# A change to a kernel

A Trainium2 kernel in Tile. Each change is traced through the code before it is run; then its result is given, and at the end why.

## The reference

~~~python
import jax, jax.numpy as jnp
from jax import lax
import numpy as np
D_MODEL = 2048
BATCH = 1
SEQ = 512
DEPTH = 1
D_MIX = D_MODEL
GM_WIDTH = D_MIX // 2
LRU_WIDTH = D_MIX - GM_WIDTH
CHUNK = 128
GM_HEADS = 8
GM_HEAD_DIM = GM_WIDTH // GM_HEADS
LRU_HEADS = 8
LRU_BLOCK = LRU_WIDTH // LRU_HEADS
LRU_CONV = 4
LRU_C = 8.0
FFN_MULT = 3
D_FF = FFN_MULT * D_MODEL
FFN_CONV = 3
IN_COLS = 2 * GM_WIDTH + 2 * LRU_WIDTH
RMS_EPS = 1e-6
LN_EPS = 1e-5
kernel_name = "hymba_style_gmlp_rglru_convffn"
def _rmsnorm(x, g):
    xf = x.astype(jnp.float32)
    y = xf * lax.rsqrt(jnp.mean(xf * xf, axis=-1, keepdims=True) + RMS_EPS)
    return (y * g.astype(jnp.float32)).astype(x.dtype)
def _layernorm(x, g, b):
    xf = x.astype(jnp.float32)
    mu = jnp.mean(xf, axis=-1, keepdims=True)
    xc = xf - mu
    y = xc * lax.rsqrt(jnp.mean(xc * xc, axis=-1, keepdims=True) + LN_EPS)
    return (y * g.astype(jnp.float32) + b.astype(jnp.float32)).astype(x.dtype)
def _causal_dwconv(x, w, b):
    k_width = w.shape[0]
    s = x.shape[1]
    xp = jnp.pad(x, ((0, 0), (k_width - 1, 0), (0, 0)))
    y = b
    for k in range(k_width):
        y = y + xp[:, k:k + s] * w[k]
    return y
def _spatial_gating(z, v_g, v_b, ws, bs):
    u, v = jnp.split(z, 2, axis=-1)
    v = _layernorm(v, v_g, v_b)
    bsz, s, _ = v.shape
    vc = v.reshape(bsz, s // CHUNK, CHUNK, GM_HEADS, GM_HEAD_DIM)
    mask = jnp.tril(jnp.ones((CHUNK, CHUNK), dtype=bool))
    w = jnp.where(mask[None], ws, jnp.zeros((), ws.dtype))
    mixed = jnp.einsum('hts,bcshd->bcthd', w, vc) + bs.T[None, None, :, :, None]
    return u * mixed.reshape(bsz, s, GM_WIDTH)
def _lru_combine(left, right):
    a1, b1 = left
    a2, b2 = right
    return a1 * a2, a2 * b1 + b2
def _rg_lru(x, wa, ba, wx, bx, lam):
    bsz, s, w = x.shape
    xh = x.reshape(bsz, s, LRU_HEADS, LRU_BLOCK)
    r = jax.nn.sigmoid(jnp.einsum('bshi,hij->bshj', xh, wa) + ba).reshape(bsz, s, w)
    i = jax.nn.sigmoid(jnp.einsum('bshi,hij->bshj', xh, wx) + bx).reshape(bsz, s, w)
    log_a = -LRU_C * r.astype(jnp.float32) * jax.nn.softplus(-lam.astype(jnp.float32))
    a = jnp.exp(log_a)
    mult = jnp.sqrt(-jnp.expm1(2.0 * log_a))
    b = mult * (i * x).astype(jnp.float32)
    _, h = lax.associative_scan(_lru_combine, (a, b), axis=1)
    return h.astype(x.dtype)
def setup_inputs(seed: int = 0) -> dict:
    key = jax.random.key(seed)
    ks = jax.random.split(key, 24)
    f32 = jnp.float32
    L = DEPTH
    def nrm(k, shape, scale):
        return jax.random.normal(k, shape, f32) * scale
    x = jax.random.normal(ks[0], (BATCH, SEQ, D_MODEL), f32)
    norm1_g = 1.0 + nrm(ks[1], (L, D_MODEL), 0.05)
    w_in = nrm(ks[2], (L, D_MODEL, IN_COLS), D_MODEL ** -0.5)
    gm_v_g = 1.0 + nrm(ks[3], (L, GM_WIDTH), 0.05)
    gm_v_b = nrm(ks[4], (L, GM_WIDTH), 0.02)
    gm_ws = nrm(ks[5], (L, GM_HEADS, CHUNK, CHUNK), CHUNK ** -0.5)
    gm_bs = 1.0 + nrm(ks[6], (L, GM_HEADS, CHUNK), 0.1)
    lru_conv_w = nrm(ks[7], (L, LRU_CONV, LRU_WIDTH), LRU_CONV ** -0.5)
    lru_conv_b = nrm(ks[8], (L, LRU_WIDTH), 0.02)
    lru_wa = nrm(ks[9], (L, LRU_HEADS, LRU_BLOCK, LRU_BLOCK), LRU_BLOCK ** -0.5)
    lru_ba = nrm(ks[10], (L, LRU_HEADS, LRU_BLOCK), 0.02)
    lru_wx = nrm(ks[11], (L, LRU_HEADS, LRU_BLOCK, LRU_BLOCK), LRU_BLOCK ** -0.5)
    lru_bx = nrm(ks[12], (L, LRU_HEADS, LRU_BLOCK), 0.02)
    a_c = jax.random.uniform(ks[13], (L, LRU_WIDTH), f32, 0.9, 0.999)
    a_base = a_c ** (1.0 / LRU_C)
    lru_lambda = jnp.log(a_base) - jnp.log1p(-a_base)
    gm_out_g = 1.0 + nrm(ks[14], (L, GM_WIDTH), 0.05)
    lru_out_g = 1.0 + nrm(ks[15], (L, LRU_WIDTH), 0.05)
    w_out = nrm(ks[16], (L, D_MIX, D_MODEL), D_MIX ** -0.5)
    norm2_g = 1.0 + nrm(ks[17], (L, D_MODEL), 0.05)
    ffn_w_up = nrm(ks[18], (L, D_MODEL, 2 * D_FF), D_MODEL ** -0.5)
    ffn_conv_w = nrm(ks[19], (L, FFN_CONV, 2 * D_FF), FFN_CONV ** -0.5)
    ffn_conv_b = nrm(ks[20], (L, 2 * D_FF), 0.02)
    ffn_w_down = nrm(ks[21], (L, D_FF, D_MODEL), D_FF ** -0.5)
    final_g = 1.0 + nrm(ks[22], (D_MODEL,), 0.05)
    return {
        "x": x, "norm1_g": norm1_g, "w_in": w_in,
        "gm_v_g": gm_v_g, "gm_v_b": gm_v_b, "gm_ws": gm_ws, "gm_bs": gm_bs,
        "lru_conv_w": lru_conv_w, "lru_conv_b": lru_conv_b,
        "lru_wa": lru_wa, "lru_ba": lru_ba, "lru_wx": lru_wx, "lru_bx": lru_bx,
        "lru_lambda": lru_lambda, "gm_out_g": gm_out_g, "lru_out_g": lru_out_g,
        "w_out": w_out, "norm2_g": norm2_g, "ffn_w_up": ffn_w_up,
        "ffn_conv_w": ffn_conv_w, "ffn_conv_b": ffn_conv_b, "ffn_w_down": ffn_w_down,
        "final_g": final_g,
    }
def reference(x, norm1_g, w_in, gm_v_g, gm_v_b, gm_ws, gm_bs, lru_conv_w, lru_conv_b,
              lru_wa, lru_ba, lru_wx, lru_bx, lru_lambda, gm_out_g, lru_out_g, w_out,
              norm2_g, ffn_w_up, ffn_conv_w, ffn_conv_b, ffn_w_down, final_g):
    for l in range(DEPTH):
        h = _rmsnorm(x, norm1_g[l])
        p = jnp.einsum('bsd,de->bse', h, w_in[l])
        z_gm = p[..., :2 * GM_WIDTH]
        g_lru = p[..., 2 * GM_WIDTH:2 * GM_WIDTH + LRU_WIDTH]
        x_lru = p[..., 2 * GM_WIDTH + LRU_WIDTH:]
        y_gm = _spatial_gating(jax.nn.gelu(z_gm), gm_v_g[l], gm_v_b[l], gm_ws[l], gm_bs[l])
        xr = _causal_dwconv(x_lru, lru_conv_w[l], lru_conv_b[l])
        y_lru = _rg_lru(xr, lru_wa[l], lru_ba[l], lru_wx[l], lru_bx[l], lru_lambda[l])
        y_lru = y_lru * jax.nn.gelu(g_lru)
        y = jnp.concatenate([_rmsnorm(y_gm, gm_out_g[l]), _rmsnorm(y_lru, lru_out_g[l])], axis=-1)
        x = x + jnp.einsum('bse,ed->bsd', y, w_out[l])
        h = _rmsnorm(x, norm2_g[l])
        up = jnp.einsum('bsd,df->bsf', h, ffn_w_up[l])
        up = _causal_dwconv(up, ffn_conv_w[l], ffn_conv_b[l])
        gate, val = jnp.split(up, 2, axis=-1)
        x = x + jnp.einsum('bsf,fd->bsd', jax.nn.gelu(gate) * val, ffn_w_down[l])
    return _rmsnorm(x, final_g)
_drawn_inputs = setup_inputs
def setup_inputs(seed=0):
    import zlib
    import numpy as np
    out = dict(_drawn_inputs(seed))
    spreads = {}
    factors = {'gm_v_g': 3.986, 'gm_v_b': 23.824, 'lru_ba': 24.114, 'lru_bx': 8.0, 'ffn_conv_b': 4.751}
    for name, (base, spread) in spreads.items():
        noise = np.random.default_rng([zlib.crc32(name.encode()), seed]).standard_normal(out[name].shape)
        drawn = base * np.exp(spread * noise) if base else spread * noise
        out[name] = __import__('jax').numpy.asarray(drawn.astype(out[name].dtype))
    for name, factor in factors.items():
        out[name] = (out[name] * factor).astype(out[name].dtype)
    return out
~~~

## The kernel

This version passes the check below.

~~~python
from contextlib import ExitStack
import concourse.bass as bass
import concourse.tile as tile
from concourse import mybir
from concourse._compat import with_exitstack
from concourse.masks import make_identity
F32 = mybir.dt.float32
F32R = mybir.dt.float32r
I32 = mybir.dt.int32
AF = mybir.ActivationFunctionType
ALU = mybir.AluOpType
P = 128
S = 512
D = 2048
KT = D // P
NS = S // P
NH = 8
RMS_EPS = 1e-6
LN_EPS = 1e-5
LOG2E = 1.4426950408889634
LN2_HI = 0.693359375
LN2_LO = -2.12194440e-4
V_N1 = 0
V_CW = V_N1 + 16
V_CB = V_CW + 32
V_BA = V_CB + 8
V_BX = V_BA + 8
V_LAM = V_BX + 8
V_GG = V_LAM + 8
V_LG = V_GG + 8
V_N2 = V_LG + 8
V_FW = V_N2 + 16
V_FB = V_FW + 288
V_END = V_FB + 96
B_U, B_V, B_G, B_X = 0, 2, 4, 6
NG = 12
AHEAD = 600
@with_exitstack
def hybrid_block(ctx: ExitStack, tc: tile.TileContext, x, xT, w_in, w_out, w_up, w_dn, wab, wsT, vec, bs, vgb, fg, out):
    nc = tc.nc
    const = ctx.enter_context(tc.tile_pool(name="const", bufs=1))
    wp = ctx.enter_context(tc.tile_pool(name="wp", bufs=2))
    tp = ctx.enter_context(tc.tile_pool(name="tp", bufs=2))
    rp = ctx.enter_context(tc.tile_pool(name="rp", bufs=4))
    pp = ctx.enter_context(tc.tile_pool(name="pp", bufs=8, space=bass.MemoryType.PSUM))
    def pool(name, side):
        return tc.alloc_tile_pool(name=name, bufs=1, side=side, reuse_waits="tile")
    def bank():
        return pp.tile([P, S], F32, name="ps", tag="ps")
    def tmp(name, n=S):
        return tp.tile([P, S + 4], F32, name=name, tag="t", bufs=15)[:, 0:n]
    vc = const.tile([P, V_END], F32, name="vc")
    with tc.high_priority(offset=2000):
        nc.scalar.dma_start(vc[:, 0:V_CW], vec[:, 0:V_CW])
    zeros = tmp("zeros")
    nc.vector.memset(zeros, 0.0)
    warm = bank()
    for _ in range(3):
        nc.tensor.matmul(warm, lhsT=zeros[:, 0:P], rhs=zeros, start=True, stop=True)
    table = const.tile([P, 1], F32, name="table")
    nc.scalar.activation(table, zeros[:, 0:1], AF.Gelu_apprx_tanh)
    ident = const.tile([P, P], F32, name="ident")
    make_identity(nc, ident)
    ones = const.tile([P, 1], F32, name="ones")
    nc.gpsimd.memset(ones, 1.0)
    def col(at):
        return vc[:, at:at + 1]
    def split(h, l, src):
        nc.scalar.copy(h, src)
        nc.vector.tensor_tensor(l, src, h.bitcast(F32), ALU.subtract)
    def split_scaled(h, l, src, g):
        nc.scalar.activation(h, src, AF.Identity, scale=g)
        nc.vector.scalar_tensor_tensor(l, src, g, h.bitcast(F32), ALU.mult, ALU.subtract)
    def wchunk(src, with_row=None):
        parts = []
        with tc.high_priority(offset=AHEAD):
            raw = wp.tile([P, 4, 512], F32, name="wraw", tag="wraw", bufs=2)
            srcv = src.rearrange("p (a b) -> p a b", a=4)
            if with_row is None:
                nc.sync.dma_start(raw, srcv)
            for i in range(2):
                h = wp.tile([P, 2, 512], F32R, name="wh", tag="wh", bufs=3)
                l = wp.tile([P, 2, 512], F32R, name="wl", tag="wl", bufs=3)
                if with_row is None:
                    split(h, l, raw[:, 2 * i:2 * i + 2])
                else:
                    for kk in range(2):
                        nc.sync.dma_start(raw[:, 2 * i + kk], srcv[:, 2 * i + kk])
                        with_row(2 * i + kk)
                        split(h[:, kk], l[:, kk], raw[:, 2 * i + kk])
                parts.append((h, l))
        return parts
    def mm3(ps, a, b, start, stop):
        ah, al = a
        bh, bl = b
        nc.tensor.matmul(ps, lhsT=ah, rhs=bh, start=start, stop=False)
        nc.tensor.matmul(ps, lhsT=ah, rhs=bl, start=False, stop=False)
        nc.tensor.matmul(ps, lhsT=al, rhs=bh, start=False, stop=stop)
    def sl(pair, *idx):
        return tuple(t[idx] for t in pair)
    def cols(pair, i):
        return tuple(t[:, i * P:(i + 1) * P] for t in pair)
    def project(w, block, act, channel_major, between=None, with_row=None):
        ps = [bank() for _ in range(4)]
        for kc in range(4):
            parts = wchunk(w[block, kc], with_row and (lambda kk: with_row(kc * 4 + kk)))
            for i, wt in enumerate(parts):
                for kk in range(2):
                    k = kc * 4 + i * 2 + kk
                    for j in range(4):
                        if channel_major:
                            a, b = sl(wt, slice(None), kk, slice(j * P, (j + 1) * P)), act[k]
                        else:
                            a, b = cols(act[k], j), sl(wt, slice(None), kk, slice(None))
                        mm3(ps[j], a, b, k == 0, k == KT - 1)
            if between is not None:
                between(kc)
        return ps
    def add_square(acc, y, first):
        if first:
            nc.scalar.activation(acc, y, AF.Square)
        else:
            sq = tmp("sq")
            nc.scalar.activation(sq, y, AF.Square)
            nc.vector.tensor_tensor(acc, acc, sq, ALU.add)
    def rsqrt(dst, v):
        n = v.shape[-1]
        y = tp.tile([P, n], F32, name="rs_y", tag="rs_y")
        t = tp.tile([P, n], F32, name="rs_t", tag="rs_t")
        p = tp.tile([P, n], F32, name="rs_p", tag="rs_p")
        nc.vector.tensor_scalar(t.bitcast(I32), v.bitcast(I32), 1, None, ALU.logical_shift_right)
        nc.vector.tensor_scalar(y.bitcast(I32), t.bitcast(I32), -1.0, float(0x5F3759DF), ALU.mult, ALU.add)
        nc.vector.scalar_tensor_tensor(t, y, -0.5, y, ALU.mult, ALU.mult)
        nc.vector.tensor_tensor(t, t, v, ALU.mult)
        nc.vector.scalar_tensor_tensor(y, t, 1.5, y, ALU.add, ALU.mult)
        nc.vector.tensor_tensor(t, y, y, ALU.mult)
        nc.vector.tensor_tensor(t, t, v, ALU.mult)
        nc.vector.tensor_scalar(p, t, 0.375, -1.25, ALU.mult, ALU.add)
        nc.vector.tensor_tensor(t, t, p, ALU.mult)
        nc.vector.scalar_tensor_tensor(dst, t, 1.875, y, ALU.add, ALU.mult)
    def rms_rstd(dst, sums, width, n):
        m = sums.shape[-1]
        v = tp.tile([P, n], F32, name="rms_v", tag="rms_v")
        if m > 1:
            nc.vector.tensor_reduce(v, sums, mybir.AxisListType.X, ALU.add)
            sums = v
        else:
            sums = sums[:, :, 0]
        nc.vector.tensor_scalar(v, sums, 1.0 / width, RMS_EPS, ALU.mult, ALU.add)
        rsqrt(dst, v)
    def along_free(dst, r):
        ps = bank()
        for st in range(NS):
            b = tp.tile([P, P], F32, name="rb", tag="rb")
            nc.vector.tensor_copy(b, r[:, st:st + 1].to_broadcast([P, P]))
            nc.tensor.transpose(ps[:, st * P:(st + 1) * P], b, ident)
        nc.vector.tensor_copy(dst, ps)
    yl = pool("yl", "left")
    yraw = yl.tile([P, NH, S], F32, name="yraw")
    xp = pool("xp", "left")
    xg = []
    def load_xg(k):
        xt = tmp("xt")
        nc.sync.dma_start(xt, xT[:, k])
        pair = tuple(xp.tile([P, S], F32R, name=f"xg{n}", tag=f"xg{n}", bufs=KT) for n in "hl")
        split_scaled(*pair, xt, col(V_N1 + k))
        xg.append(pair)
    ss1 = const.tile([P, NS, 4], F32, name="ss1")
    rstd1 = const.tile([P, NS], F32, name="rstd1")
    rstd1b = const.tile([P, S], F32, name="rstdb", tag="rstdb")
    xv = x.rearrange("(st p) d -> st p d", p=P)
    rows = []
    def norm1(kc):
        if kc == 1:
            with tc.high_priority(offset=100):
                nc.sync.dma_start(vc[:, V_CW:V_END], vec[:, V_CW:V_END])
                for st in range(NS):
                    rows.append(rp.tile([P, D], F32, name="xs1", tag="r"))
                    nc.sync.dma_start(rows[st], xv[st])
        elif kc == 2:
            for st in range(NS):
                for i in range(4):
                    nc.scalar.activation(tmp("sq"), rows[st][:, i * 512:(i + 1) * 512], AF.Square, accum_out=ss1[:, st, i:i + 1])
            rms_rstd(rstd1, ss1, D, NS)
        elif kc == 3:
            along_free(rstd1b, rstd1)
    px0 = project(w_in, B_X, xg, True, norm1, load_xg)
    hb = const.tile([P, 16], F32, name="hb")
    nc.vector.tensor_scalar(hb, vc[:, V_BA:V_BA + 16], 0.5, None, ALU.mult)
    def small(name):
        return const.tile([P, NH], F32, name=name)
    lam = vc[:, V_LAM:V_LAM + 8]
    nl, nx, nr, ne, c2 = small("nl"), small("nx"), small("nr"), small("ne"), small("c2")
    nc.vector.tensor_scalar(nl, lam, -1.0, 0.0, ALU.mult, ALU.max)
    nc.vector.tensor_scalar(nx, lam, -1.0, None, ALU.mult)
    nc.vector.tensor_tensor(nx, nx, lam, ALU.min)
    nc.vector.tensor_scalar(nx, nx, -87.0, None, ALU.max)
    nc.vector.tensor_scalar(ne, nx, LOG2E, 12582912.0, ALU.mult, ALU.add)
    nc.vector.tensor_scalar(ne, ne, 12582912.0, None, ALU.subtract)
    nc.vector.scalar_tensor_tensor(nr, ne, -LN2_HI, nx, ALU.mult, ALU.add)
    nc.vector.scalar_tensor_tensor(nr, ne, -LN2_LO, nr, ALU.mult, ALU.add)
    nc.vector.tensor_scalar(c2, nr, 1.0 / 5040, None, ALU.mult)
    for f in (720, 120, 24, 6, 2, 1):
        nc.vector.scalar_tensor_tensor(c2, c2, 1.0 / f, nr, ALU.add, ALU.mult)
    nc.vector.tensor_scalar(nx.bitcast(I32), ne, 127.0, 8388608.0, ALU.add, ALU.mult)
    nc.vector.scalar_tensor_tensor(ne, c2, 1.0, nx, ALU.add, ALU.mult)
    nc.vector.tensor_scalar(nr, ne, 2.0, None, ALU.add)
    nc.vector.reciprocal(nr, nr)
    nc.vector.tensor_tensor(nr, ne, nr, ALU.mult)
    nc.vector.tensor_tensor(nx, nr, nr, ALU.mult)
    nc.vector.tensor_scalar(c2, nx, 1.0 / 15, None, ALU.mult)
    for f in (13, 11, 9, 7, 5, 3):
        nc.vector.scalar_tensor_tensor(c2, c2, 1.0 / f, nx, ALU.add, ALU.mult)
    nc.vector.scalar_tensor_tensor(c2, c2, 1.0, nr, ALU.add, ALU.mult)
    nc.vector.scalar_tensor_tensor(c2, c2, 2.0, nl, ALU.mult, ALU.add)
    nc.vector.tensor_scalar(c2, c2, 2.0, None, ALU.mult)
    def padded(ps, scale, pad):
        t = tmp("pad", S + 4)
        nc.gpsimd.memset(t[:, 0:pad], 0.0)
        nc.vector.tensor_tensor(t[:, pad:pad + S], ps, scale, ALU.mult)
        return t
    def taps(dst, t, width, at, step, bias):
        nc.scalar.activation(dst, t[:, width - 1:width - 1 + S], AF.Identity, bias=bias, scale=col(at + (width - 1) * step))
        for i in range(width - 2, -1, -1):
            nc.vector.scalar_tensor_tensor(dst, t[:, i:i + S], col(at + i * step), dst, ALU.mult, ALU.add)
    def lru_in(ps, half):
        xr4 = rp.tile([P, 4, S], F32, name="xr4", tag="r")
        rows = [padded(ps[j], rstd1b, 3) for j in range(4)]
        for j in range(4):
            e = half * 4 + j
            taps(xr4[:, j], rows[j], 4, V_CW + e, 8, col(V_CB + e))
        return xr4
    def lru_gate(xr4, t4, half, j):
        e = half * 4 + j
        gates = []
        with tc.high_priority(offset=300):
            raw = tmp("graw", 2 * P).rearrange("p (a b) -> p a b", a=2)
            nc.gpsimd.dma_start(raw, wab[e])
            ga = tuple(xp.tile([P, 2, P], F32R, name=f"ga{n}", tag=f"ga{n}", bufs=2) for n in "hl")
            split(*ga, raw)
        pair = tuple(yl.tile([P, S], F32R, name=f"xr{n}", tag=f"xr{n}", bufs=2) for n in "hl")
        split(*pair, xr4[:, j])
        for n in range(2):
            ps = bank()
            mm3(ps, sl(ga, slice(None), n, slice(None)), pair, True, True)
            t = tmp("gate")
            nc.scalar.activation(t, ps, AF.Tanh, bias=hb[:, n * 8 + e:n * 8 + e + 1], scale=0.5)
            gates.append(t)
        nc.scalar.activation(t4[:, j], gates[0], AF.Tanh, bias=c2[:, e:e + 1], scale=c2[:, e:e + 1])
        nc.vector.scalar_tensor_tensor(xr4[:, j], gates[1], 1.0, xr4[:, j], ALU.add, ALU.mult)
    sqs = const.tile([P, S], F32, name="sqs")
    def lru_scan(ix4, t4, half):
        s4 = rp.tile([P, 4, S], F32, name="s4", tag="r")
        nc.scalar.activation(s4, t4, AF.Sqrt)
        for j in range(4):
            t, s, b = t4[:, j], s4[:, j], ix4[:, j]
            nc.vector.tensor_scalar(s, s, 1e-18, None, ALU.max)
            q = tmp("q")
            nc.vector.reciprocal(q, s)
            nc.vector.tensor_tensor(q, q, t, ALU.mult)
            nc.vector.tensor_tensor(q, q, s, ALU.add)
            nc.vector.tensor_tensor(b, b, q, ALU.mult)
            nc.vector.tensor_scalar(q, t, 1.0, None, ALU.add)
            nc.vector.reciprocal(s, q)
            nc.vector.scalar_tensor_tensor(b, b, 0.5, s, ALU.mult, ALU.mult)
            nc.vector.scalar_tensor_tensor(t, t, 1.0, s, ALU.subtract, ALU.mult, reverse0=True)
            nc.vector.tensor_tensor_scan(s, t, b, 0.0, ALU.mult, ALU.add)
        return s4
    def lru_out(h4, gl, half):
        for j in range(4):
            e = half * 4 + j
            y = yraw[:, e]
            nc.vector.tensor_tensor(y, h4[:, j], gl[j], ALU.mult)
            add_square(sqs, y, e == 0)
    def gelu_gate(ps):
        gl = []
        for j in range(4):
            g = tmp("g")
            nc.vector.tensor_tensor(g, ps[j], rstd1b, ALU.mult)
            nc.scalar.activation(g, g, AF.Gelu_apprx_tanh)
            gl.append(g)
        return gl
    def gates_of(xr4, half):
        t4 = rp.tile([P, 4, S], F32, name="t4", tag="r")
        return t4, lambda kc: lru_gate(xr4, t4, half, kc)
    xr0 = lru_in(px0, 0)
    t0, step = gates_of(xr0, 0)
    px1 = project(w_in, B_X + 1, xg, True, step)
    xr1 = lru_in(px1, 1)
    h0 = lru_scan(xr0, t0, 0)
    gl0 = gelu_gate(project(w_in, B_G, xg, True))
    lru_out(h0, gl0, 0)
    t1, step = gates_of(xr1, 1)
    gl1 = gelu_gate(project(w_in, B_G + 1, xg, True, step))
    h1 = lru_scan(xr1, t1, 1)
    lru_out(h1, gl1, 1)
    def gelu_rows(b):
        ps = project(w_in, b, xg, False)
        t = rp.tile([P, NS, S], F32, name="uv", tag="r")
        for st in range(NS):
            nc.scalar.activation(t[:, st], ps[st], AF.Gelu_apprx_tanh, scale=rstd1[:, st:st + 1])
        return t
    vv = [gelu_rows(B_V + i) for i in range(2)]
    bn = const.tile([P, NS, 2, 6], F32, name="bn")
    mv = const.tile([P, NS, 2], F32, name="mv")
    rv = const.tile([P, NS], F32, name="rv")
    vvar = const.tile([P, NS], F32, name="vvar")
    for st in range(NS):
        for i in range(2):
            nc.vector.bn_stats(bn[:, st, i], vv[i][:, st])
        nc.vector.bn_aggr(mv[:, st], bn[:, st].rearrange("p a b -> p (a b)"))
    nc.vector.tensor_scalar(vvar, mv[:, :, 1], LN_EPS, None, ALU.add)
    rsqrt(rv, vvar)
    vgb_t = [[tmp("vgb") for _ in range(2)] for _ in range(2)]
    for a in range(2):
        for i in range(2):
            nc.gpsimd.dma_start(vgb_t[a][i], vgb[a:a + 1, i * 512:(i + 1) * 512].broadcast_to([P, 512]))
    for i in range(2):
        for st in range(NS):
            t = vv[i][:, st]
            nc.vector.tensor_scalar(t, t, mv[:, st, 0:1], rv[:, st:st + 1], ALU.subtract, ALU.mult)
            nc.vector.tensor_tensor(t, t, vgb_t[0][i], ALU.mult)
            nc.vector.tensor_tensor(t, t, vgb_t[1][i], ALU.add)
    uu = []
    for i in range(2):
        ps = project(w_in, B_U + i, xg, True)
        t = rp.tile([P, 4, S], F32, name="uu", tag="r")
        for j in range(4):
            nc.vector.tensor_tensor(t[:, j], ps[j], rstd1b, ALU.mult)
            nc.scalar.activation(t[:, j], t[:, j], AF.Gelu_apprx_tanh)
        uu.append(t)
    xp.release()
    yg = pool("yg", "right")
    ygm = [tuple(yg.tile([P, S], F32R, name=f"ygm{n}", tag=f"ygm{n}", bufs=NH) for n in "hl") for _ in range(NH)]
    vp = pool("vp", "right")
    sqg = vp.tile([P, S], F32, name="sqg")
    ylru = []
    for e in range(NH):
        if e < 2:
            pair = tuple(yl.tile([P, S], F32R, name=f"xr{n}", tag=f"xr{n}", bufs=2) for n in "hl")
        else:
            pair = tuple(vp.tile([P, S], F32R, name=f"ylru{n}", tag=f"ylru{n}", bufs=NH - 2) for n in "hl")
        split_scaled(*pair, yraw[:, e], col(V_LG + e))
        ylru.append(pair)
    ws = vp.tile([P, NH, P], F32, name="ws")
    nc.gpsimd.dma_start(ws, wsT.rearrange("p (h t) -> p h t", h=NH))
    nc.gpsimd.affine_select(ws, ws, pattern=[[0, NH], [1, P]], compare_op=ALU.is_ge, fill=0.0, base=0, channel_multiplier=-1)
    bsb = vp.tile([P, NH, P], F32, name="bsb")
    nc.gpsimd.dma_start(bsb.rearrange("p h t -> p (h t)"), bs.broadcast_to([P, NH * P]))
    x2 = [None] * 4
    rstd_l = const.tile([P, NS], F32, name="rstd_l")
    rstd_g = const.tile([P, NS], F32, name="rstd_g")
    def out_proj(d, half, ysrc, rstd, x_in, between=None):
        ps = [bank() for _ in range(NS)]
        for c in range(2):
            parts = wchunk(w_out[d, half * 2 + c])
            for i, wt in enumerate(parts):
                for kk in range(2):
                    e = c * 4 + i * 2 + kk
                    for st in range(NS):
                        mm3(ps[st], cols(ysrc[e], st), sl(wt, slice(None), kk, slice(None)), e == 0, e == NH - 1)
            if between is not None:
                between(c)
        for st in range(NS):
            nc.vector.scalar_tensor_tensor(x_in[:, st], ps[st], rstd[:, st:st + 1], x_in[:, st], ALU.mult, ALU.add)
    def load_x(d):
        t = rp.tile([P, NS, 512], F32, name="x2", tag="r")
        nc.gpsimd.dma_start(t, x.rearrange("(st p) d -> p st d", p=P)[:, :, d * 512:(d + 1) * 512])
        return t
    def channel_rstd(dst, sq):
        ps = bank()
        for st in range(NS):
            nc.tensor.matmul(ps[:, st:st + 1], lhsT=sq[:, st * P:(st + 1) * P], rhs=ones, start=True, stop=True)
        v = const.tile([P, NS, 1], F32, name="sq_s", tag="sq_s")
        nc.vector.tensor_copy(v[:, :, 0], ps[:, 0:NS])
        rms_rstd(dst, v, 1024, NS)
    def spatial(i):
        for j in range(4):
            h = i * 4 + j
            ps = bank()
            for c in range(NS):
                nc.tensor.matmul(ps[:, c * P:(c + 1) * P], lhsT=vv[i][:, c, j * P:(j + 1) * P], rhs=ws[:, h], start=True, stop=True)
            y = uu[i][:, j]
            m = tmp("mix")
            nc.vector.tensor_tensor(m.rearrange("p (c t) -> p c t", c=NS), ps.rearrange("p (c t) -> p c t", c=NS), bsb[:, h:h + 1].broadcast_to([P, NS, P]), ALU.add)
            nc.vector.tensor_tensor(y, y, m, ALU.mult)
            split_scaled(*ygm[h], y, col(V_GG + h))
            add_square(sqg, y, h == 0)
    def lru_norm(c):
        if c == 0:
            channel_rstd(rstd_l, sqs)
        spatial(c)
    x2[0] = load_x(0)
    out_proj(0, 1, ylru, rstd_l, x2[0], lru_norm)
    for d in range(1, 4):
        x2[d] = load_x(d)
        out_proj(d, 1, ylru, rstd_l, x2[d], lambda c: channel_rstd(rstd_g, sqg) if (d, c) == (3, 0) else None)
    vp.release()
    yl.release()
    np_ = pool("np_", "left")
    xn = []
    ss2 = const.tile([P, NS, 4], F32, name="ss2")
    def norm_in(d):
        for st in range(NS):
            sq = tmp("sq")
            nc.scalar.activation(sq, x2[d][:, st], AF.Square, accum_out=ss2[:, st, d:d + 1])
        for j in range(4):
            k = d * 4 + j
            ps = bank()
            for st in range(NS):
                nc.tensor.transpose(ps[:, st * P:(st + 1) * P], x2[d][:, st, j * P:(j + 1) * P], ident)
            pair = tuple(np_.tile([P, S], F32R, name=f"xn{n}", tag=f"xn{n}", bufs=KT) for n in "hl")
            split_scaled(*pair, ps, col(V_N2 + k))
            xn.append(pair)
    for d in range(4):
        out_proj(d, 0, ygm, rstd_g, x2[d], lambda c: norm_in(d - 1) if d and c == 0 else None)
    rstd2 = const.tile([P, NS], F32, name="rstd2")
    rstd2b = const.tile([P, S], F32, name="rstdb", tag="rstdb")
    def last_norm(kc):
        if kc == 0:
            norm_in(3)
            rms_rstd(rstd2, ss2, D, NS)
        elif kc == 2:
            along_free(rstd2b, rstd2)
    yg.release()
    ap = pool("ap", "right")
    def up_gate(g):
        ps = project(w_up, g, xn, True, last_norm if g == 0 else None)
        res = []
        for j in range(4):
            f = g * 4 + j
            t = padded(ps[j], rstd2b, 2)
            c = tmp("c")
            taps(c, t, 3, V_FW + f, 96, col(V_FB + f))
            nc.scalar.activation(c, c, AF.Gelu_apprx_tanh)
            res.append(c)
        return res
    def up_val(g, gates):
        ps = project(w_up, NG + g, xn, True)
        a = tuple(ap.tile([P, 4, S], F32R, name=f"a{n}", tag=f"a{n}", bufs=2) for n in "hl")
        for j in range(4):
            f = 48 + g * 4 + j
            t = padded(ps[j], rstd2b, 2)
            c = tmp("c")
            taps(c, t, 3, V_FW + f, 96, col(V_FB + f))
            nc.vector.tensor_tensor(c, c, gates[j], ALU.mult)
            split(a[0][:, j], a[1][:, j], c)
        return a
    def down(g, a):
        for d in range(4):
            ps = [bank() for _ in range(NS)]
            for i, wt in enumerate(wchunk(w_dn[g, d])):
                for kk in range(2):
                    f = i * 2 + kk
                    for st in range(NS):
                        mm3(ps[st], sl(a, slice(None), f, slice(st * P, (st + 1) * P)), sl(wt, slice(None), kk, slice(None)), f == 0, f == 3)
            for st in range(NS):
                nc.vector.tensor_tensor(x2[d][:, st], x2[d][:, st], ps[st], ALU.add)
    prev = None
    for g in range(NG):
        gates = up_gate(g)
        a = up_val(g, gates)
        if prev is not None and g < NG - 1:
            down(g - 1, prev)
        last, prev = prev, a
    np_.release()
    fp = pool("fp", "left")
    down(NG - 2, last)
    wd = []
    for d in range(4):
        raw = wp.tile([P, 2048], F32, name="wraw", tag="wraw", bufs=2)
        nc.sync.dma_start(raw, w_dn[NG - 1, d])
        pair = tuple(fp.tile([P, 4, 512], F32R, name=f"wd{n}", tag=f"wd{n}", bufs=4) for n in "hl")
        split(*pair, raw.rearrange("p (a b) -> p a b", a=4))
        wd.append(pair)
    fgb = []
    for d in range(4):
        t = tmp("fgb")
        nc.gpsimd.dma_start(t, fg[:, d * 512:(d + 1) * 512].broadcast_to([P, 512]))
        fgb.append(t)
    ss3 = const.tile([P, NS, 5], F32, name="ss3")
    rstd3 = const.tile([P, NS], F32, name="rstd3")
    for st in range(NS):
        last_rows = st == NS - 1
        pieces = [(d, 0, 512) for d in range(4)]
        if last_rows:
            pieces[3:] = [(3, 0, 256), (3, 256, 512)]
        for n, (d, lo, hi) in enumerate(pieces):
            ps = bank()[:, 0:hi - lo]
            for f in range(4):
                mm3(ps, sl(prev, slice(None), f, slice(st * P, (st + 1) * P)), sl(wd[d], slice(None), f, slice(lo, hi)), f == 0, f == 3)
            t = x2[d][:, st, lo:hi]
            nc.vector.tensor_tensor(t, t, ps, ALU.add)
            sq = tmp("sq")
            nc.scalar.activation(sq[:, 0:hi - lo], t, AF.Square, accum_out=ss3[:, st, n:n + 1])
            if last_rows and n < 3:
                nc.gpsimd.tensor_tensor(t, t, fgb[d][:, lo:hi], ALU.mult)
        rms_rstd(rstd3[:, st:st + 1], ss3[:, st:st + 1, 0:len(pieces)], D, 1)
        r = rstd3[:, st:st + 1]
        for n, (d, lo, hi) in enumerate(pieces):
            t = x2[d][:, st, lo:hi]
            if not last_rows or n >= 3:
                nc.vector.scalar_tensor_tensor(t, t, r, fgb[d][:, lo:hi], ALU.mult, ALU.mult)
            elif n % 2:
                nc.vector.tensor_scalar(t, t, r, None, ALU.mult)
            else:
                nc.scalar.mul(t, t, r)
            eng = nc.scalar if last_rows and n % 2 == 0 else nc.sync
            eng.dma_start(out[st * P:(st + 1) * P, d * 512 + lo:d * 512 + hi], t)
    fp.release()
    ap.release()
def kernel(**inputs):
    import numpy as np
    import concourse.bacc as bacc
    from concourse.bass_utils import run_bass_kernel_spmd
    def c(a):
        return np.ascontiguousarray(a)
    i = {k: np.asarray(v) for k, v in inputs.items()}
    x = i["x"][0]
    def rows(a):
        return a.reshape(-1, P).T
    vec = np.concatenate(
        [rows(i["norm1_g"][0])]
        + [rows(i["lru_conv_w"][0, k]) for k in range(4)]
        + [rows(i["lru_conv_b"][0]), rows(i["lru_ba"][0].reshape(-1)), rows(i["lru_bx"][0].reshape(-1)), rows(i["lru_lambda"][0])]
        + [rows(i["gm_out_g"][0]), rows(i["lru_out_g"][0]), rows(i["norm2_g"][0])]
        + [rows(i["ffn_conv_w"][0, k]) for k in range(3)]
        + [rows(i["ffn_conv_b"][0])],
        axis=1,
    )
    arrays = {
        "x": c(x),
        "xT": c(x.T.reshape(KT, P, S).transpose(1, 0, 2)),
        "w_in": c(i["w_in"][0].reshape(4, 4, P, 8, 512).transpose(3, 0, 2, 1, 4)).reshape(8, 4, P, 2048),
        "w_out": c(i["w_out"][0].reshape(4, 4, P, 4, 512).transpose(3, 0, 2, 1, 4)).reshape(4, 4, P, 2048),
        "w_up": c(i["ffn_w_up"][0].reshape(4, 4, P, 24, 512).transpose(3, 0, 2, 1, 4)).reshape(24, 4, P, 2048),
        "w_dn": c(i["ffn_w_down"][0].reshape(NG, 4, P, 4, 512).transpose(0, 3, 2, 1, 4)).reshape(NG, 4, P, 2048),
        "wab": c(np.stack([i["lru_wa"][0], i["lru_wx"][0]], axis=2)),
        "wsT": c(i["gm_ws"][0].transpose(2, 0, 1)).reshape(P, 1024),
        "vec": c(vec),
        "bs": c(i["gm_bs"][0]).reshape(1, 1024),
        "vgb": c(np.stack([i["gm_v_g"][0], i["gm_v_b"][0]])),
        "fg": c(i["final_g"]).reshape(1, D),
    }
    nc = bacc.Bacc("TRN2", target_bir_lowering=False, num_devices=1)
    args = [nc.dram_tensor(n, a.shape, mybir.dt.from_np(a.dtype), kind="ExternalInput").ap() for n, a in arrays.items()]
    args.append(nc.dram_tensor("out", (S, D), F32, kind="ExternalOutput").ap())
    with tile.TileContext(nc) as tc:
        hybrid_block(tc, *args)
    r = run_bass_kernel_spmd(nc, [arrays], core_ids=[0])
    return r.results[0]["out"].reshape(1, S, D)
~~~

## The check

Each version is built for the chip and then run in the instruction-level simulator with its race detector on. The run must end, and the outputs must be finite and agree with the reference within bounds. A version can fail by a data race, a semaphore race, a deadlock, NaN or inf, wrong values, a read of memory that it has not written, or a refusal by the build. The simulator fills memory that was never written with NaN and refuses most reads of bytes that still belong to an earlier tile. Tile gives a tile its slot at its first write; tiles of one tag take their slots in the order in which the code first writes them, while other ready work may be reordered; a deadlock over slots is found when the kernel is built.

## Change 1, to the kernel above

~~~diff
--- before.py
+++ after.py
@@ -52,6 +52,7 @@
     vc = const.tile([P, V_END], F32, name="vc")
     with tc.high_priority(offset=2000):
         nc.scalar.dma_start(vc[:, 0:V_CW], vec[:, 0:V_CW])
+    nc.scalar.dma_start(vc[:, V_CW:V_END], vec[:, V_CW:V_END])
     zeros = tmp("zeros")
     nc.vector.memset(zeros, 0.0)
     warm = bank()
@@ -148,6 +149,11 @@
             sums = sums[:, :, 0]
         nc.vector.tensor_scalar(v, sums, 1.0 / width, RMS_EPS, ALU.mult, ALU.add)
         rsqrt(dst, v)
+    def channel_rstd(dst, sq, width):
+        ps = bank()
+        for st in range(NS):
+            nc.tensor.matmul(ps[:, st:st + 1], lhsT=sq[:, st * P:(st + 1) * P], rhs=ones, start=True, stop=True)
+        rms_rstd(dst, ps[:, 0:NS].rearrange("p (a b) -> p a b", b=1), width, NS)
     def along_free(dst, r):
         ps = bank()
         for st in range(NS):
@@ -159,32 +165,26 @@
     yraw = yl.tile([P, NH, S], F32, name="yraw")
     xp = pool("xp", "left")
     xg = []
+    sqx = const.tile([P, S], F32, name="sqs")
     def load_xg(k):
         xt = tmp("xt")
-        nc.sync.dma_start(xt, xT[:, k])
+        (nc.sync if k < 4 else nc.gpsimd).dma_start(xt, xT[:, k])
         pair = tuple(xp.tile([P, S], F32R, name=f"xg{n}", tag=f"xg{n}", bufs=KT) for n in "hl")
         split_scaled(*pair, xt, col(V_N1 + k))
         xg.append(pair)
-    ss1 = const.tile([P, NS, 4], F32, name="ss1")
+        add_square(sqx, xt, k == 0)
     rstd1 = const.tile([P, NS], F32, name="rstd1")
     rstd1b = const.tile([P, S], F32, name="rstdb", tag="rstdb")
-    xv = x.rearrange("(st p) d -> st p d", p=P)
-    rows = []
     def norm1(kc):
-        if kc == 1:
-            with tc.high_priority(offset=100):
-                nc.sync.dma_start(vc[:, V_CW:V_END], vec[:, V_CW:V_END])
-                for st in range(NS):
-                    rows.append(rp.tile([P, D], F32, name="xs1", tag="r"))
-                    nc.sync.dma_start(rows[st], xv[st])
-        elif kc == 2:
-            for st in range(NS):
-                for i in range(4):
-                    nc.scalar.activation(tmp("sq"), rows[st][:, i * 512:(i + 1) * 512], AF.Square, accum_out=ss1[:, st, i:i + 1])
-            rms_rstd(rstd1, ss1, D, NS)
+        if kc == 2:
+            channel_rstd(rstd1, sqx, D)
         elif kc == 3:
             along_free(rstd1b, rstd1)
-    px0 = project(w_in, B_X, xg, True, norm1, load_xg)
+    def load_rows(k):
+        upto = k + 1 if k < 4 else min(KT, 4 + (k - 3) * 3 // 2)
+        while len(xg) < upto:
+            load_xg(len(xg))
+    px0 = project(w_in, B_X, xg, True, norm1, load_rows)
     hb = const.tile([P, 16], F32, name="hb")
     nc.vector.tensor_scalar(hb, vc[:, V_BA:V_BA + 16], 0.5, None, ALU.mult)
     def small(name):
@@ -233,7 +233,7 @@
     def lru_gate(xr4, t4, half, j):
         e = half * 4 + j
         gates = []
-        with tc.high_priority(offset=300):
+        with tc.high_priority(offset=AHEAD):
             raw = tmp("graw", 2 * P).rearrange("p (a b) -> p a b", a=2)
             nc.gpsimd.dma_start(raw, wab[e])
             ga = tuple(xp.tile([P, 2, P], F32R, name=f"ga{n}", tag=f"ga{n}", bufs=2) for n in "hl")
@@ -248,7 +248,7 @@
             gates.append(t)
         nc.scalar.activation(t4[:, j], gates[0], AF.Tanh, bias=c2[:, e:e + 1], scale=c2[:, e:e + 1])
         nc.vector.scalar_tensor_tensor(xr4[:, j], gates[1], 1.0, xr4[:, j], ALU.add, ALU.mult)
-    sqs = const.tile([P, S], F32, name="sqs")
+    sqs = sqx
     def lru_scan(ix4, t4, half):
         s4 = rp.tile([P, 4, S], F32, name="s4", tag="r")
         nc.scalar.activation(s4, t4, AF.Sqrt)
@@ -367,13 +367,6 @@
         t = rp.tile([P, NS, 512], F32, name="x2", tag="r")
         nc.gpsimd.dma_start(t, x.rearrange("(st p) d -> p st d", p=P)[:, :, d * 512:(d + 1) * 512])
         return t
-    def channel_rstd(dst, sq):
-        ps = bank()
-        for st in range(NS):
-            nc.tensor.matmul(ps[:, st:st + 1], lhsT=sq[:, st * P:(st + 1) * P], rhs=ones, start=True, stop=True)
-        v = const.tile([P, NS, 1], F32, name="sq_s", tag="sq_s")
-        nc.vector.tensor_copy(v[:, :, 0], ps[:, 0:NS])
-        rms_rstd(dst, v, 1024, NS)
     def spatial(i):
         for j in range(4):
             h = i * 4 + j
@@ -388,13 +381,13 @@
             add_square(sqg, y, h == 0)
     def lru_norm(c):
         if c == 0:
-            channel_rstd(rstd_l, sqs)
+            channel_rstd(rstd_l, sqs, 1024)
         spatial(c)
     x2[0] = load_x(0)
     out_proj(0, 1, ylru, rstd_l, x2[0], lru_norm)
     for d in range(1, 4):
         x2[d] = load_x(d)
-        out_proj(d, 1, ylru, rstd_l, x2[d], lambda c: channel_rstd(rstd_g, sqg) if (d, c) == (3, 0) else None)
+        out_proj(d, 1, ylru, rstd_l, x2[d], lambda c: channel_rstd(rstd_g, sqg, 1024) if (d, c) == (3, 0) else None)
     vp.release()
     yl.release()
     np_ = pool("np_", "left")
~~~

### Trace

1. The diff, hunk by hunk.
 - Hunk 1: a second ScalarE-queue DMA fills `vc[:, V_CW:V_END]` at the start. It touches tile `vc` in pool `const`.
 - Hunk 2: `channel_rstd(dst, sq, width)` moves up. It takes one bank of tag `ps` and hands `ps[:, 0:NS]`, viewed as [P, 4, 1], straight to `rms_rstd`.
 - Hunk 3: `sqx` ([P, S], named "sqs") is created early. `load_xg` uses the gpsimd queue for k >= 4 and adds squares. `ss1`, `xv`, `rows` and the `xs1` tiles of tag `r` go. `load_rows` prefetches ahead, and `norm1` only acts at kc 2 and 3.
 - Hunk 4: the gate load's priority offset goes from 300 to 600 (tags `t`, `gah`, `gal`).
 - Hunk 5: `sqs = sqx`.
 - Hunks 6 and 7: the old `channel_rstd` with its copy into `sq_s` goes, and the callers pass 1024.

2. `vc` coverage. The early DMA writes columns 0 to V_CW = 16, and the new one writes 16 to V_END. The two ranges are disjoint and together cover the tile. The first read outside 0:16 is `hb`, from `vc[:, V_BA:V_BA + 16]`, traced after the new DMA, so Tile gives it a wait. `col(V_N1 + k)` with k up to 15 stays inside the first range. Removing the old DMA at kc == 1 leaves no reader without a writer.

3. The prefetch loop by hand. For k = 0..3, `upto` = 1, 2, 3, 4. Then `4 + (k - 3) * 3 // 2` gives: k=4 → 5; k=5 → 7; k=6 → 8; k=7 → 10; k=8 → 11; k=9 → 13; k=10 → 14; k=11 → 16. From k=12 the `min` holds it at 16. Can `act[k]` be indexed before it exists? `upto >= k + 1` in every row, and `wchunk` calls `with_row` for all four k of a chunk before the chunk's matmuls are traced. The list is long enough, and exactly 16 pairs are made, matching `bufs=KT`.

4. Is `sqx` complete when it is reduced? `between(2)` runs after the chunk whose last call is `load_rows(11)`, which has already reached 16. The 16th `add_square` is therefore traced before `channel_rstd(rstd1, sqx, D)`, and the matmuls depend on the last add. A cap one step slower would have given a partial sum; k=11 gives 4 + 24 // 2 = 16, so nothing is missing.

5. First write of `sqx`. At k=0, `add_square(sqx, xt, True)` runs `nc.scalar.activation(acc, y, AF.Square)` over all 512 columns. Later trips square into a fresh `sq` and add on VectorE. No unwritten bytes are read.

6. The value. `xt` is `xT[:, k]`: partition p holds channel k*128+p, and the free axis is the token. `sqx[p, s]` sums 16 channels. `lhsT=sq[:, st*P:(st+1)*P]` against `ones` [P, 1] gives, for output row m, the sum over p at token st*128+m. That is all 2048 squares, laid out as [token in tile, st], which is the layout `rstd1` had. `1.0 / width` with D = 2048 is the mean. The squares are of raw `xt`, before the `norm1_g` scale, as the reference wants.

7. PSUM flags. Four matmuls with `start=True` write columns 0..3 of one bank. The Trainium skill's PSUM page says `first_mm` clears bits and not data over the bank, so the earlier columns keep their values, and no column accumulates later. The project's four open groups are in other banks, since live tiles never share one. Live banks at kc=2 are 4 + 1, and `along_free` takes one more, against 8.

8. The new PSUM operand. `rms_rstd` sees `sums.shape[-1]` = 1, takes `sums[:, :, 0]`, a [P, 4] fp32 view, and `nc.vector.tensor_scalar(v, sums, ...)` reads it into SBUF tile `v`. It is one PSUM tensor input on VectorE with an SBUF output, which the PSUM page permits. `v` is [P, 4], so the shapes agree. The `m > 1` branch still serves `ss2` and `ss3`. The removed `sq_s` has no other reader.

9. Tag `t`, 15 slots. In code order each load takes one `xt`, and from k=1 one `sq`. `xt` ends with its Square and `sq` with its add, so the peak in code order is 2. Could the batch of loads at k=5 or k=11 wedge? Each tile's releases depend only on instructions before the next load, and first writes within a tag keep code order, so the earliest unissued instruction can always get its slot. `wraw`, `wh` and `wl` are not held by a load.

10. Queue change. Slots of tag `t` now pass between DMAs from sync and gpsimd. The DMA page warns that nothing but the completion semaphore orders them. Each `xt` DMA is traced by Tile with waits on the slot's previous accessors, and the readers wait on its own completion. A plain fp32 copy is legal from gpsimd, and the shapes [P, 512] match.

11. Priority 600 for the gates. Could `graw` or `ga` overtake the holders of their slots? `gah` and `gal` have 2 buffers each, used in the same call. Priority changes only the order of ready work; slot and data dependencies remain. The argument of step 9 covers a cycle.

12. `sqs = sqx`. `lru_out` at e == 0 overwrites the whole tile with a ScalarE Square, traced after the `rstd1` matmuls that read it. Is the write-after-read ordered? The same tile object carries the history, so ScalarE waits for the PE. The next reader, `channel_rstd(rstd_l, sqs, 1024)`, sees e = 0..7 only.

13. Names and space. `ones`, `rms_rstd`, `add_square` and `sqx` all exist before their first call. `rows` in `lru_in` is local. `ss1` and `sq_s` vanish and `sqx` replaces `sqs` at equal size, so space shrinks. Tag `r` keeps its 2048-element tiles and loses four users. `ones` is memset before any `channel_rstd`.

14. Weighing. No fault stands. The riskiest access is the matmul read of `sqx` at kc == 2, closed by `upto = ... min(KT, 4 + (k - 3) * 3 // 2)` reaching 16 at k=11. Next is the direct PSUM read in `rms_rstd`, which is legal on VectorE. The forecast is a pass.

Verdict before the run: it passes the check (chance of passing: 93 in 100).

### Result

The version passed the check.

## Why change 1 passed

A near version gave wrong values:

~~~text
output 0 (1, 512, 2048): relative error 4.174e-02 (under 2e-2 is asked for); farthest at (0, 370, 35): 0.17707648873329163 for -0.038125813007354736
~~~

From that version to this one:

~~~diff
--- before.py
+++ after.py
@@ -169,5 +169,5 @@
     def load_xg(k):
         xt = tmp("xt")
-        nc.sync.dma_start(xt, xT[:, k])
+        (nc.sync if k < 4 else nc.gpsimd).dma_start(xt, xT[:, k])
         pair = tuple(xp.tile([P, S], F32R, name=f"xg{n}", tag=f"xg{n}", bufs=KT) for n in "hl")
         split_scaled(*pair, xt, col(V_N1 + k))
@@ -181,5 +181,9 @@
         elif kc == 3:
             along_free(rstd1b, rstd1)
-    px0 = project(w_in, B_X, xg, True, norm1, load_xg)
+    def load_rows(k):
+        upto = k + 1 if k < 4 else min(KT, 4 + (k - 3) * 3 // 2)
+        while len(xg) < upto:
+            load_xg(len(xg))
+    px0 = project(w_in, B_X, xg, True, norm1, load_rows)
     hb = const.tile([P, 16], F32, name="hb")
     nc.vector.tensor_scalar(hb, vc[:, V_BA:V_BA + 16], 0.5, None, ALU.mult)
~~~

`norm1(2)` runs after chunk 2 of `project`, which has then called `with_row` for k = 0..11. `channel_rstd(rstd1, sqx, D)` divides by D = 2048, so all 16 rows of squares must already be in `sqx`. The line that ensures it is `upto = k + 1 if k < 4 else min(KT, 4 + (k - 3) * 3 // 2)`: at k = 11 it gives 4 + 12 = 16.

The near version passed `load_xg` itself, one row per k. At kc == 2 `sqx` held 12 of 16 rows. The last four adds were traced after the reduction, so Tile ordered them behind its read. The sum covered 1536 of 2048 channels, the mean was about 3/4 of the true one and `rstd1` about 1.15 times too large. Every byte of `sqx` that the reduction read had been written, which fits a finite error (4.174e-02) with no race or NaN.

`Gelu_apprx_tanh` is nonlinear, so the output normalisations do not remove the factor. The other differing line moves loads for k >= 4 to `nc.gpsimd`; it alters no value.

The deciding rule comes from the code: Tile keeps traced dependencies and cannot know that a sum is unfinished.

On a chip. No chip run of this version is shown, and a pass in the simulator leaves that open.

The trace in hindsight. The forecast was right. Step 4 decided it: it placed the sixteenth `add_square` before the reduction, using the schedule of step 3, whose eight values recount correctly. It also named the partial sum that the near version produced. Step 12 says "The next reader, `channel_rstd(rstd_l, sqs, 1024)`"; after the overwrite at e == 0 the first reader is `nc.vector.tensor_tensor(acc, acc, sq, ALU.add)` at e = 1. The conclusion there stands, since that add is ordered on the same tile. The pass settles, for the checker, the doubts on slots in steps 9 and 11, on the queue change in step 10 and on the direct PSUM read in step 8.

To carry over. When a norm's sum of squares is built inside the load callback of a matmul loop, count how many rows have been added at the trip where the sum is reduced, and compare that with the divisor.
